# A change to a kernel

A Trainium2 kernel in Tile. Each change is traced through the code before it is run; then its result is given, and at the end why.

## The inputs

From the reference program:

~~~python
D_MODEL = 1024
BATCH = 1
SEQ = 256
DEPTH = 2
HEAD_DIM = 64
A_HEADS = 4
IDX_HEADS = 8
IDX_DIM = 64
DSA_TOPK_MAX = 256
DSA_IDX_SCALE = (IDX_HEADS ** -0.5) * (IDX_DIM ** -0.5)
B_HEADS = 4
MOBA_BLOCK = 256
MOBA_TOPK = 3
MOBA_Q_CHUNK = 64
C_HEADS = 8
Q_BLOCK = 128
D_FF = 2816
ROPE_THETA = 10000.0
RMS_EPS = 1e-6
A_WIDTH = A_HEADS * HEAD_DIM
B_WIDTH = B_HEADS * HEAD_DIM
C_WIDTH = C_HEADS * HEAD_DIM
MIX_WIDTH = A_WIDTH + B_WIDTH + C_WIDTH
IN_SIZES = (A_WIDTH, HEAD_DIM, HEAD_DIM, IDX_HEADS * IDX_DIM, IDX_DIM, IDX_HEADS,
            B_WIDTH, B_WIDTH, B_WIDTH,
            C_WIDTH, C_WIDTH, C_WIDTH, C_HEADS, C_WIDTH)
IN_WIDTH = sum(IN_SIZES)
kernel_name = "hybrid_dsa_moba_fox_macaron"
_drawn_inputs = setup_inputs
def setup_inputs(seed: int = 0) -> dict:
    key = jax.random.key(seed)
    ks = jax.random.split(key, 24)
    def w(k, shape, fan_in):
        return jax.random.normal(k, shape, jnp.float32) * (fan_in ** -0.5)
    def gain(k, shape):
        return 1.0 + 0.05 * jax.random.normal(k, shape, jnp.float32)
    return {
        "x": jax.random.normal(ks[0], (BATCH, SEQ, D_MODEL), jnp.float32),
        "ffn1_norm": gain(ks[1], (DEPTH, D_MODEL)),
        "ffn1_w_gate": w(ks[2], (DEPTH, D_MODEL, D_FF), D_MODEL),
        "ffn1_w_up": w(ks[3], (DEPTH, D_MODEL, D_FF), D_MODEL),
        "ffn1_w_down": w(ks[4], (DEPTH, D_FF, D_MODEL), D_FF),
        "mix_norm": gain(ks[5], (DEPTH, D_MODEL)),
        "w_in": w(ks[6], (DEPTH, D_MODEL, IN_WIDTH), D_MODEL),
        "forget_bias": jax.random.uniform(ks[7], (DEPTH, C_HEADS), jnp.float32, 1.0, 4.0),
        "a_q_norm": gain(ks[8], (DEPTH, HEAD_DIM)),
        "a_k_norm": gain(ks[9], (DEPTH, HEAD_DIM)),
        "b_q_norm": gain(ks[10], (DEPTH, HEAD_DIM)),
        "b_k_norm": gain(ks[11], (DEPTH, HEAD_DIM)),
        "c_q_norm": gain(ks[12], (DEPTH, HEAD_DIM)),
        "c_k_norm": gain(ks[13], (DEPTH, HEAD_DIM)),
        "w_out": w(ks[14], (DEPTH, MIX_WIDTH, D_MODEL), MIX_WIDTH),
        "ffn2_norm": gain(ks[15], (DEPTH, D_MODEL)),
        "ffn2_w_gate": w(ks[16], (DEPTH, D_MODEL, D_FF), D_MODEL),
        "ffn2_w_up": w(ks[17], (DEPTH, D_MODEL, D_FF), D_MODEL),
        "ffn2_w_down": w(ks[18], (DEPTH, D_FF, D_MODEL), D_FF),
    }
def setup_inputs(seed=0):
    import zlib
    import numpy as np
    out = dict(_drawn_inputs(seed))
    spreads = {}
    factors = {'a_q_norm': 6.051,
     'a_k_norm': 5.381,
     'b_q_norm': 6.539,
     'b_k_norm': 7.018,
     'c_q_norm': 6.051,
     'c_k_norm': 5.632}
    for name, (base, spread) in spreads.items():
        noise = np.random.default_rng([zlib.crc32(name.encode()), seed]).standard_normal(out[name].shape)
        drawn = base * np.exp(spread * noise) if base else spread * noise
        out[name] = __import__('jax').numpy.asarray(drawn.astype(out[name].dtype))
    for name, factor in factors.items():
        out[name] = (out[name] * factor).astype(out[name].dtype)
    return out
~~~

## The kernel

This version passes the check below. Parts that the changes do not touch are left out, as marked.

~~~python
import itertools
from contextlib import ExitStack
import numpy as np
import concourse.bass as bass
import concourse.tile as tile
from concourse import mybir
from concourse._compat import with_exitstack
F32 = mybir.dt.float32
F32R = mybir.dt.float32r
I32 = mybir.dt.int32
AF = mybir.ActivationFunctionType
ALU = mybir.AluOpType
AX = mybir.AxisListType
PSUM = bass.MemoryType.PSUM
P = 128
S = 256
D = 1024
KT = D // P
DFF = 2816
NF = DFF // P
DEPTH = 2
HD = 64
TOPK = 64
EPS = 1e-6
NEG = -1e30
IDX_SCALE = (8 ** -0.5) * (64 ** -0.5)
RSQRT_MAGIC = 1597463007.0 - (1 << 22) - (1 << 30)
RAW_BUFS = 5
SPLIT_BUFS = 8
HID_BUFS = 6
DOWN_LAG = 4
WARM = 6
BRIDGE = 3
P_BUFS = 4
EARLY = "Q S q m0 e0 m1 e1 m2 e2 b0 b1 m3 B0 B1 e3 j"
AC_ORDER = """
# ... lines 37 to 42 left out
B_TURN, A_ROPE, B_STEP, A_ROOT, A_TURN, SUMS_STEP, TOP_STEP, A_STEP = 18, 18, 20, 21.3, 28.5, 21, 15, 30
CHUNKS = [
# ... lines 45 to 53 left out
OUT_ORDER = [2, 3, 0, 1, 4, 5, 6, 7]
class Weights:
    def __init__(self, tc, raw_pool, split_pool):
        self.nc = tc.nc
        self.raw_pool, self.split_pool = raw_pool, split_pool
        self.raws, self.units = [], []
        self.raw_tiles, self.split_tiles, self.srcs = {}, {}, {}
        self.left = []
        self.by_hand = 0
        self.n_dma = self.n_raw_done = self.n_split = self.n_low = self.n_used = 0
    def add_raw(self, shape, parts):
        self.raws.append((shape, parts))
        self.left.append(0)
        return len(self.raws) - 1
    def add_unit(self, raw, view, n, shape):
        self.units.append((raw, view, n, shape))
        self.left[raw] += 1
    def issue(self):
        while self.n_dma < len(self.raws) and self.n_dma < self.n_raw_done + RAW_BUFS:
            shape, parts = self.raws[self.n_dma]
            n = shape[0] * shape[1]
            t = self.raw_pool.tile([P, 2048], F32, name="raw", tag="raw")
            self.raw_tiles[self.n_dma] = t[:, :n].rearrange("p (a b) -> p a b", a=shape[0])
            if self.n_dma >= self.by_hand:
                for i in range(len(parts)):
                    self.load(self.n_dma, i)
            self.n_dma += 1
    def load(self, raw, i):
        at, src = self.raws[raw][1][i]
        self.nc.sync.dma_start(self.raw_tiles[raw][at], src)
    def pump(self, count=1, low=None):
        for _ in range(count):
            if self.n_split - self.n_used >= SPLIT_BUFS - 1:
                return
            if self.n_split < len(self.units):
                self.high()
            if self.n_low < self.n_split - (self.n_split < len(self.units)):
                self.low(low)
    def high_tiles(self):
        raw, view, n, shape = self.units[self.n_split]
        src = view(self.raw_tiles[raw])
        h = self.split_pool.tile([P, 1024], F32R, name="wh", tag="wh")
        l = self.split_pool.tile([P, 1024], F32R, name="wl", tag="wl")
        hv = h[:, :n].rearrange("p (a b) -> p a b", a=shape)
        lv = l[:, :n].rearrange("p (a b) -> p a b", a=shape)
        self.split_tiles[self.n_split] = (hv, lv)
        self.srcs[self.n_split] = src
        self.n_split += 1
        return src, hv, lv
    def high(self):
        src, hv, _ = self.high_tiles()
        self.nc.scalar.copy(hv, src)
    def low(self, engine=None):
        hv, lv = self.split_tiles[self.n_low]
        (engine or self.nc.vector).tensor_tensor(lv, self.srcs[self.n_low], hv.bitcast(F32), op=ALU.subtract)
        self.low_done()
    def low_done(self):
        del self.srcs[self.n_low]
        raw = self.units[self.n_low][0]
        self.n_low += 1
        self.left[raw] -= 1
        if self.left[raw] == 0:
            self.n_raw_done += 1
            self.issue()
    def unit(self, i):
        assert self.n_low > i
        return self.split_tiles[i]
    def take(self):
        while self.n_low <= self.n_used:
            self.low()
        r = self.split_tiles.pop(self.n_used)
        self.n_used += 1
        return r
@with_exitstack
def kernel_body(ctx: ExitStack, tc: tile.TileContext, x, ffn1_norm, ffn1_w_gate, ffn1_w_up, ffn1_w_down,
# ... lines 129 to 131 left out
    cp = ctx.enter_context(tc.tile_pool(name="cp", bufs=1))
    raw_pool = ctx.enter_context(tc.tile_pool(name="raw", bufs=RAW_BUFS))
    split_pool = ctx.enter_context(tc.tile_pool(name="split", bufs=SPLIT_BUFS))
    xp = ctx.enter_context(tc.tile_pool(name="xp", bufs=1))
    hp = ctx.enter_context(tc.tile_pool(name="hp", bufs=HID_BUFS))
    tp = ctx.enter_context(tc.tile_pool(name="tp", bufs=9))
    sm = ctx.enter_context(tc.tile_pool(name="sm", bufs=4))
    at = ctx.enter_context(tc.tile_pool(name="at", bufs=1))
    pp = ctx.enter_context(tc.tile_pool(name="pp", bufs=4))
    psum = ctx.enter_context(tc.tile_pool(name="psum", bufs=4, space=PSUM))
    dp = ctx.enter_context(tc.tile_pool(name="dp", bufs=1, space=bass.MemoryType.DRAM))
    ctx.enter_context(tc.manual_schedule())
    V, A, G, T = nc.vector, nc.scalar, nc.gpsimd, nc.tensor
    def bank(tag):
        return psum.tile([P, 512], F32, name="ps_" + tag, tag=tag)
    def turn(ps, i, src):
        for e, b in enumerate(ps):
            r = slice(64 * e, 64 * e + 64)
            T.transpose(b[:, 64 * i:64 * i + 64], src[r], ident[r, r])
    def turned(ps, dst, copies):
        for e, copy in enumerate(copies):
            d = dst[..., 64 * e:64 * e + 64]
            n = 64
            for k in d.shape[1:-1]:
                n *= k
            src = ps[e][:, :n]
            if len(d.shape) == 3:
                src = src.rearrange("p (b j) -> p b j", j=64)
            else:
                src = src.rearrange("p (a b j) -> p a b j", a=d.shape[1], j=64)
            copy(d, src)
    def by_block(ap):
        return ap.rearrange("p h (t c) -> p (h t) c", c=P)
    def tmp(n):
        return tp.tile([P, 512], F32, name="tmp", tag="tmp")[:, :n]
    trunk = xp.tile([P, 2, D], F32, name="trunk")
    cst = cp.tile([P, 384], F32, name="cst")
    ident = cp.tile([P, P], F32, name="ident")
    rows, more_rows = tmp(P)[:16], tmp(P)[:32]
    gT = cp.tile([P, 48], F32, name="gT")
    def load_gains(to, g, eng):
        eng.dma_start(to, g.rearrange("l (k p) -> (l k) p", p=P))
    def turn_gains():
        ps = bank("gu")
        T.transpose(ps[:, :16], rows, ident[:16, :16])
        V.tensor_copy(gT[:, 0:16], ps[:, :16])
    ones = cp.tile([P, P], F32, name="ones")
    G.memset(ones, 1.0)
    minus_half = cp.tile([P, 32], F32, name="minus_half")
    G.memset(minus_half, -0.5)
    G.affine_select(out=ident, in_=ones, pattern=[[-1, P]], compare_op=ALU.is_equal, fill=0.0, base=0,
                    channel_multiplier=1)
    def load_x(mp):
        cols = slice(256 * mp, 256 * mp + 256)
        nc.sync.dma_start(trunk[:, :, cols], x[0].rearrange("(t p) d -> p t d", p=P)[:, :, cols])
    load_x(0)
    load_gains(rows, ffn1_norm, nc.scalar)
    A.activation(tmp(P), ones, AF.Exp)
    def head_gains(l):
        gb = at.tile([P, 4, HD], F32, name="gb", tag="sg")
        for i, g in enumerate((a_q_norm, a_k_norm, b_q_norm, b_k_norm)):
            nc.sync.dma_start(gb[:, i], bass.AP(tensor=g.tensor, offset=g.offset + l * HD, ap=[[0, P], [1, HD]]))
        return gb
    W = Weights(tc, raw_pool, split_pool)
    def add_ffn(wg, wu, wd, first=False):
        gsrc, usrc, dsrc = (w.rearrange("(k p) c -> p k c", p=P) for w in (wg, wu, wd))
        rid = {}
        def half(kind, i):
            j = i // 2
            if (kind, j) not in rid:
                if kind == "d":
                    rid[kind, j] = W.add_raw((2, D), [(np.s_[:], dsrc[:, 2 * j:2 * j + 2, :])])
                else:
                    src = gsrc if kind == "g" else usrc
                    src = src[:, :, 256 * j:256 * j + 256]
                    cuts = [np.s_[:]]
                    if first and j < 2:
                        cuts = ([np.s_[:, 0:2], np.s_[:, 2:4], np.s_[:, 4:8]],
                                [np.s_[:, :, 0:P], np.s_[:, :, P:2 * P]])[j]
                    rid[kind, j] = W.add_raw((KT, 256), [(c, src[c]) for c in cuts])
            o = i % 2
            if kind == "d":
                W.add_unit(rid[kind, j], lambda r, o=o: r[:, o:o + 1, :], D, 1)
            elif first and j == 0:
                W.add_unit(rid[kind, j], lambda r, o=o: r[:, 4 * o:4 * o + 4], D, 4)
            else:
                W.add_unit(rid[kind, j], lambda r, o=o: r[:, :, o * P:(o + 1) * P], D, KT)
        for f in range(NF):
            half("g", f)
            half("u", f)
            if f == NF - 1:
                half("d", f - 1 - DOWN_LAG)
            if DOWN_LAG <= f != NF - 2:
                half("d", f - DOWN_LAG)
        for k in range(NF - DOWN_LAG, NF):
            half("d", k)
    def add_mixer(wi, wo):
        isrc = wi.rearrange("(k p) c -> p k c", p=P)
        osrc = wo.rearrange("(k p) c -> p k c", p=P)
        for _, cols in CHUNKS:
            n = sum(c[1] for c in cols)
            for hf in range(2):
                r = W.add_raw((4, n), [(np.s_[:, :, o:o + w], isrc[:, 4 * hf:4 * hf + 4, c:c + w])
                                       for c, w, o in cols])
                for i in range(2):
                    W.add_unit(r, lambda r, i=i: r[:, 2 * i:2 * i + 2, :], 2 * n, 2)
        for j in range(0, 8, 2):
            k0 = OUT_ORDER[j]
            r = W.add_raw((2, D), [(np.s_[:], osrc[:, k0:k0 + 2, :])])
            for i in range(2):
                W.add_unit(r, lambda r, i=i: r[:, i:i + 1, :], D, 1)
    for l in range(DEPTH):
        add_ffn(ffn1_w_gate[l], ffn1_w_up[l], ffn1_w_down[l], l == 0)
        add_mixer(w_in[l], w_out[l])
        add_ffn(ffn2_w_gate[l], ffn2_w_up[l], ffn2_w_down[l])
    W.by_hand = 4
# ... lines 248 to 264 left out
    W.issue()
    fb = cp.tile([P, DEPTH, 8], F32, name="fb")
    gc = cp.tile([P, 2, DEPTH], F32, name="gc")
    def load_small():
        nc.sync.dma_start(cst, const)
        nc.sync.dma_start(fb, bass.AP(tensor=forget_bias.tensor, offset=forget_bias.offset,
                                      ap=[[0, P], [8, DEPTH], [1, 8]]))
        for i, g in enumerate((c_q_norm, c_k_norm)):
            for e in range(2):
                nc.sync.dma_start(gc[HD * e:HD * (e + 1), i], g.rearrange("l d -> d l"))
    future = cst[:, 0:P]
    cs = cst[:, P:3 * P].rearrange("p (t c) -> p t c", t=2)
    causal = cp.tile([P, 3 * P], F32, name="causal")
    cqa = [at.tile([P, 8, HD], F32, name=f"cqa{t}", tag=f"cqa{t}") for t in range(2)]
    cka = [at.tile([P, 8, HD], F32, name=f"cka{t}", tag=f"cka{t}") for t in range(2)]
    va = [at.tile([P, 8, HD], F32, name=f"va{t}", tag=f"va{t}") for t in range(2)]
    lf = at.tile([P, 2, 8], F32, name="lf", tag="lf")
    sums_of = dp.tile([8, S], F32, name="sums_of")
    vA = [at.tile([P, HD], F32, name=f"vA{t}", tag=f"vA{t}") for t in range(2)]
    vB = [at.tile([P, 4, HD], F32, name=f"vB{t}", tag=f"vB{t}") for t in range(2)]
    def mm(o, l, r, start, stop):
        T.matmul(o, l, r, start=start, stop=stop, skip_group_check=True)
    def mm3(o, lhs, rhs, start, stop):
        mm(o, lhs[0], rhs[0], start, False)
        mm(o, lhs[0], rhs[1], False, False)
        mm(o, lhs[1], rhs[0], False, stop)
    def rsqrt(dst, src, per, n, tag):
        y = sm.tile([P, 32], F32, name="y_" + tag, tag="y_" + tag, bufs=1)[:, :n]
        V.tensor_scalar(dst, src, per, EPS, op0=ALU.mult, op1=ALU.add)
        G.tensor_tensor(y, dst, minus_half[:, :n], op=ALU.pow)
        return y
    class Norm:
        def __init__(self, which, l):
            self.col = 16 * which + 8 * l
            self.x = xp.tile([P, KT, 2, S], F32R, name="xhl", tag="xhl")
            self.h, self.l = self.x[:, :, 0], self.x[:, :, 1]
            self.ss = sm.tile([P, 4], F32, name="ss4", tag="ss4")
        def high(self, m, src):
            A.activation(self.h[:, m], src, AF.Copy, scale=gT[:, self.col + m:self.col + m + 1])
        def low(self, m, src):
            V.scalar_tensor_tensor(self.l[:, m], src, gT[:, self.col + m:self.col + m + 1],
                                   self.h[:, m].bitcast(F32), op0=ALU.mult, op1=ALU.subtract)
        def turn(self, mp):
            ps = bank("acc").rearrange("p (m s) -> p m s", m=2)
            for t in range(2):
                for i in range(2):
                    T.transpose(ps[:, i, t * P:(t + 1) * P], trunk[:, t, (2 * mp + i) * P:(2 * mp + i + 1) * P], ident)
            return ps
        def half(self, c):
            ps = [self.turn(2 * c + i) for i in range(2)]
            srcs = [(4 * c + i, ps[i // 2][:, i % 2]) for i in range(4)]
            for m, src in srcs:
                self.high(m, src)
            for m, src in srcs:
                self.low(m, src)
            for t in range(2):
                self.squares(t, c)
        def squares(self, t, c):
            A.activation(tmp(512), trunk[:, t, 512 * c:512 * c + 512], AF.Square,
                         accum_out=self.ss[:, 2 * c + t:2 * c + t + 1])
        def sums(self):
            a = sm.tile([P, 2], F32, name="msq", tag="msq")
            V.tensor_tensor(a, self.ss[:, 0:2], self.ss[:, 2:4], op=ALU.add)
            self.r = rsqrt(a, a, 1.0 / D, 2, "n")
        def broadcast(self, more=False):
            ps = bank("acc")
            for t in range(2):
                T.transpose(ps[:, t * P:(t + 1) * P], self.r[:, t:t + 1].to_broadcast([P, P]), ident)
            if more:
                T.transpose(ps[:, S:S + 32], more_rows, ident[:32, :32])
            self.rb = xp.tile([P, S], F32, name="rb", tag="rb")
            A.copy(self.rb, ps[:, :S])
            if more:
                A.copy(gT[:, 16:48], ps[:, S:S + 32])
    def tokens(o, q, hid, w, start, stop, cols=slice(0, 512)):
        t, c = q % 2, q // 2
        mm3(o, [h[:, t * P:(t + 1) * P] for h in hid], [v[:, 0, 512 * c + cols.start:512 * c + cols.stop] for v in w],
            start, stop)
    def residual(q, ps, factor, cols=slice(0, 512)):
        t, c = q % 2, q // 2
        d = trunk[:, t, 512 * c + cols.start:512 * c + cols.stop]
        V.scalar_tensor_tensor(d, ps, factor, d, op0=ALU.mult, op1=ALU.add)
        return d
    def ffn(norm, nxt, aside=None, first=False):
        hid = {}
        def down(k):
            w = W.take()
            for q in range(4):
                tokens(acc[q], q, hid[k], w, k == 0, False)
            del hid[k]
        def finish(ks):
            ws = [(k, W.take()) for k in ks]
            dst = out[0].rearrange("(t p) d -> p t d", p=P)
            for q in range(4):
                for c in ((0, 512),) if q < 3 else ((0, 256), (256, 512)):
                    c = slice(*c)
                    o = bank("gu")[:, :S] if c.start else acc[q][:, c]
                    if c.start:
                        residual(q, acc[q][:, c], 0.25, c)
                    for k, w in ws:
                        tokens(o, q, hid[k], w, c.start > 0 and k == ks[0], k == ks[-1], c)
                    d = residual(q, o, 0.25, c)
                    at = 512 * (q // 2) + c.start
                    nc.sync.dma_start(dst[:, q % 2, at:at + c.stop - c.start], d)
        class Pair:
            def __init__(self, ws=None):
                self.ws = ws or [[[v[:, k] for k in range(KT)] for v in W.take()] for _ in range(2)]
                self.ps = [bank("gu").rearrange("p (a b) -> p a b", a=2) for _ in range(2)]
            def wide(self, ks):
                for w, ps in zip(self.ws, self.ps):
                    for k in ks:
                        mm(ps, w[0][k], norm.x[:, k], k == 0, False)
            def narrow(self, ks):
                for w, ps in zip(self.ws, self.ps):
                    for k in ks:
                        mm(ps[:, 0], w[1][k], norm.h[:, k], False, k == KT - 1)
            def swapped(self, between):
                for w, ps in zip(self.ws, self.ps):
                    for k in range(KT):
                        mm(ps[:, 0], w[1][k], norm.h[:, k], k == 0, False)
                between()
                for w, ps in zip(self.ws, self.ps):
                    for k in range(KT):
                        mm(ps, w[0][k], norm.x[:, k], False, k == KT - 1)
                return self.ps
            def both(self, ks=range(KT)):
                self.wide(ks)
                self.narrow(ks)
                return self.ps
        def summed(ps):
            o = tmp(S)
            A.copy(o, ps[:, 1])
            V.tensor_tensor(o, ps[:, 0], o, op=ALU.add)
            return o
        def gated(t_):
            V.tensor_tensor(t_, t_, norm.rb, op=ALU.mult)
            th = tmp(S)
            A.activation(th, t_, AF.Tanh, scale=0.5)
            return t_, th
        def hidden(f, t_, th, u, pumps=1):
            late = f >= NF - 2
            V.tensor_tensor(t_, u, t_, op=ALU.mult)
            hh = hp.tile([P, S], F32R, name="hh", tag="hh")
            hl = hp.tile([P, S], F32R, name="hl", tag="hl")
            (V.tensor_copy if late else A.copy)(hh, t_)
            if not late:
                W.pump(pumps)
            V.tensor_tensor(hl, t_, hh.bitcast(F32), op=ALU.subtract)
            if late:
                W.pump(pumps)
            hid[f] = (hh, hl)
        def silu(t_, th):
            V.scalar_tensor_tensor(t_, th, 1.0, t_, op0=ALU.add, op1=ALU.mult)
            V.tensor_tensor(t_, t_, norm.rb, op=ALU.mult)
        def opening():
            low = [W.high_tiles() for _ in range(2)]
            p0, p1 = (Pair([[[v[:, k, f * P:(f + 1) * P] for k in range(4)] for v in (h, l)] for _, h, l in low])
                      for f in range(2))
            def split(i, m, high, E):
                src, h, l = low[i]
                ks = slice(2 * m, 2 * m + 2)
                high(h[:, ks], src[:, ks])
                E.tensor_tensor(l[:, ks], src[:, ks], h[:, ks].bitcast(F32), op=ALU.subtract)
            def wide(i, k):
                for p in (p0, p1):
                    mm(p.ps[i], p.ws[i][0][k], norm.x[:, k], k == 0, False)
            def narrow(i, k):
                for p in (p0, p1):
                    mm(p.ps[i][:, 0], p.ws[i][1][k], norm.h[:, k], False, False)
            def turn(mp):
                ps = []
                for m in (2 * mp, 2 * mp + 1):
                    ps.append(bank("acc")[:, :S])
                    for t in range(2):
                        T.transpose(ps[-1][:, t * P:(t + 1) * P], trunk[:, t, m * P:(m + 1) * P], ident)
                return ps
            def parts(mp, ps):
                for i in range(2):
                    norm.high(2 * mp + i, ps[i])
                for i in range(2):
                    norm.low(2 * mp + i, ps[i])
            def squares(c):
                for t in range(2):
                    norm.squares(t, c)
            xT = turn(0)
            warm_up(BRIDGE)
            for m in range(2):
# ... lines 452 to 457 left out
                if m:
                    xT = turn(2)
                for k in ks:
                    narrow(0, k)
                if m:
                    squares(0)
                    parts(2, xT)
                xT = turn(2 * m + 1)
                for k in ks:
                    wide(1, k)
# ... lines 468 to 470 left out
            for _ in range(2):
                W.low_done()
                W.take()
            src, h, _ = W.high_tiles()
            G.tensor_copy(h, src)
# ... lines 476 to 478 left out
            squares(1)
            high = [W.take() for _ in range(2)]
            for f, p in enumerate((p0, p1)):
                for w, u in zip(p.ws, high):
                    for part, v in zip(w, u):
                        part.extend(v[:, k, f * P:(f + 1) * P] for k in range(4))
            return p0, p1
        lo, hi = range(KT // 2), range(KT // 2, KT)
        if first:
            p0, p1 = opening()
        else:
            p0, p1 = Pair(), Pair()
            p0.wide(lo)
            norm.half(1)
            p0.narrow(lo)
            p1.both(lo)
        W.pump()
        norm.sums()
        (g0, u0), (g1, u1) = p0.both(hi), p1.ps
        W.pump()
        g0, u0 = summed(g0), summed(u0)
        W.pump()
        p1.wide(hi)
        norm.broadcast(first)
        p1.narrow(hi)
        W.pump()
        t_, th = gated(g0)
        if not first:
            W.pump()
        silu(t_, th)
        hidden(0, t_, th, u0, int(not first))
        acc = [bank("acc") for _ in range(4)]
        for f in range(1, NF):
            last = f == NF - 1
            def lagging():
                if DOWN_LAG <= f != NF - 2:
                    down(f - DOWN_LAG - last)
            if f == 1:
                g, u = g1, u1
            elif f % 2:
                g, u = Pair().swapped(lagging)
            else:
                p = Pair()
                p.wide(range(KT))
                lagging()
                p.narrow(range(KT))
                g, u = p.ps
            if last:
                W.pump()
            low_first = first and f == 1
            g = summed(g)
            if low_first:
                W.low()
            if not last:
                u = summed(u)
            t_, th = gated(g)
            if last:
                W.low()
                down(f - DOWN_LAG)
            else:
                if low_first:
                    W.high()
                else:
                    W.pump()
                if f == 1:
                    lagging()
                if f >= DOWN_LAG:
                    W.pump()
            silu(t_, th)
            hidden(f, t_, th, summed(u) if last else u, 3 if last else 1 + (first and f in (2, 3)))
            if f == 4 and first:
                load_small()
            if f == 8 and aside:
                aside()
        ks = list(range(NF - DOWN_LAG, NF))
        return tail(acc, hid, ks, 0.25, nxt) if nxt else finish(ks)
    def tail(acc, rhs, ks, factor, make_norm):
        nxt = make_norm()
        ws = dict(zip(ks, [W.take() for _ in ks]))
        for q in range(4):
            for k in ks:
                tokens(acc[q], q, rhs[k], ws[k], False, k == ks[-1])
            residual(q, acc[q], factor)
            if q == 2:
                nxt.half(0)
        W.pump()
        return nxt
    tab = at.tile([P, 4, 2, 2, HD], F32, name="tab")
    gq = at.tile([P, HD], F32, name="gq")
    def mixer_tables(l):
        gb = head_gains(l)
        for i in range(4):
            g = gb[:, i]
            if i % 2 == 0:
                G.tensor_scalar(gq, g, HD ** -0.5, None, op0=ALU.mult)
                g = gq
            gs = g[:, None, :].to_broadcast([P, 2, HD])
            G.tensor_tensor(tab[:, i, 0], cs[:, :, 0:64], gs, op=ALU.mult)
            G.tensor_tensor(tab[:, i, 1, :, 0:32], cs[:, :, 64:96], gs[:, :, 32:64], op=ALU.mult)
            G.tensor_tensor(tab[:, i, 1, :, 32:64], cs[:, :, 96:128], gs[:, :, 0:32], op=ALU.mult)
    def mixer(l, norm, nxt):
        side, count = [], itertools.count()
        step = [0]
        def at_step(n, fn):
            side.append((n, next(count), fn))
        def run_side():
            due = sorted(x for x in side if x[0] <= step[0])
            for x in due:
                x[2]()
            side[:] = [x for x in side if x[0] > step[0]]
        def heads(ap, n):
            return ap.rearrange("p (h d) -> p h d", h=n)
        def rope(x, ta, tb, E=G):
            n = x.shape[1]
            bc = lambda a: a[:, None, :].to_broadcast([P, n, a.shape[1]])
            b = tp.tile([P, S], F32, name="swapped", tag="swapped", bufs=2)
            b = heads(b[:, :n * HD], n)
            G.tensor_tensor(b[:, :, 0:32], x[:, :, 32:64], bc(tb[:, 0:32]), op=ALU.mult)
            G.tensor_tensor(b[:, :, 32:64], x[:, :, 0:32], bc(tb[:, 32:64]), op=ALU.mult)
            E.tensor_tensor(x, x, bc(ta), op=ALU.mult)
            E.tensor_tensor(x, x, b, op=ALU.add)
        def scale_heads(dst, x, rs):
            n = dst.shape[1]
            wide = x.to_broadcast([P, n, HD]) if x.shape[1] < n else x
            G.tensor_tensor(dst, wide, rs[:, :, None].to_broadcast([P, n, HD]), op=ALU.mult)
        def squares(ps, t, n):
            sq = tmp(64 * n)
            A.activation(sq, ps, AF.Square, scale=norm.r[:, t:t + 1])
            return heads(sq, n)
        def square_sums(ss, sq):
            V.tensor_reduce(ss, sq, axis=AX.X, op=ALU.add)
        def head_rs(ss, n, tag):
            return rsqrt(ss, ss, 1.0 / HD, n, tag)
        def minus(rs, n, tag):
            m = sm.tile([P, 32], F32, name="minus_" + tag, tag="minus_" + tag, bufs=1)[:, :n]
            G.tensor_scalar(m, rs, -1.0, None, op0=ALU.mult)
            return m
        def evac(dst, ps, t, scale=None):
            A.activation(dst, ps, AF.Copy, scale=norm.r[:, t:t + 1])
        def pairs_T(dst, *xs):
            ps = [bank("acc") for _ in range(2)]
            i = itertools.count()
            for x in xs:
                for j in range(0, x[0].shape[1], P):
                    for t in range(2):
                        turn(ps, next(i), x[t][:, j:j + P])
            turned(ps, by_block(dst), (A.copy, A.copy))
        def products(bs, cols, q, k, start):
            for e, b in enumerate(bs):
                rows_ = slice(HD * e, HD * (e + 1))
                mm(b[:, cols], q[rows_], k[rows_], start, True)
        st = {}
        def post_iq(ps):
            rot = [[hp.tile([P, S], F32, name="iqr", tag="hl") for _ in range(2)] for t in range(2)]
            for t in range(2):
                for jj in range(2):
                    evac(rot[t][jj], ps[t][:, jj * S:(jj + 1) * S], t)
                    rope(heads(rot[t][jj], 4), cs[:, t, 0:64], cs[:, t, 64:128], V)
            def turn_iq():
                st["iqT"] = at.tile([P, 4, S], F32, name="iqT", tag="kT")
                pairs_T(st["iqT"], *[[rot[t][jj] for t in range(2)] for jj in range(2)])
            at_step(9, turn_iq)
        def post_ib(ps):
            ss = sm.tile([P, 2, 4], F32, name="ssbq", tag="ss")
            st["iw"] = at.tile([P, 2, 8], F32, name="iw", tag="iw")
            fg = at.tile([P, 2, 8], F32, name="fg", tag="fg")
            la = at.tile([P, 2, 8], F32, name="la", tag="la")
            small = [at.tile([P, 80], F32, name=f"ix{t}", tag=f"ix{t}") for t in range(2)]
            rot = [hp.tile([P, S], F32, name="bqr", tag="hl") for _ in range(2)]
            ikd = [at.tile([P, 2, HD], F32, name=f"ikd{t}", tag=f"kd{t}") for t in range(2)]
# ... lines 649 to 651 left out
            for t in range(2):
                x = small[t][:, None, 0:64]
                rope(x, cs[:, t, 0:64], cs[:, t, 64:128], V)
                V.tensor_copy(ikd[t], x.to_broadcast([P, 2, HD]))
                V.tensor_tensor(fg[:, t], small[t][:, 72:80], fb[:, l], op=ALU.add)
                V.tensor_scalar(st["iw"][:, t], small[t][:, 64:72], IDX_SCALE, None, op0=ALU.mult)
            sq = []
            for t in range(2):
                evac(rot[t], ps[t][:, 72:328], t)
                sq.append(squares(ps[t][:, 72:328], t, 4))
                rope(heads(rot[t], 4), tab[:, 2, 0, t], tab[:, 2, 1, t])
            def bq_norm():
                for t in range(2):
                    square_sums(ss[:, t], sq[t])
                st["rb"] = minus(head_rs(ss.rearrange("p t h -> p (t h)"), 8, "bq"), 8, "b")
            at_step(9, bq_norm)
            st["bq"] = rot
            def log_sigmoid():
                A.activation(la, fg, AF.Abs)
                A.activation(la, la, AF.Exp, scale=-1.0)
                A.activation(la, la, AF.Ln, bias=1.0)
                A.activation(small[0][:, 0:1], ones[:, 0:1], AF.Exp)
            at_step(SUMS_STEP - 3, log_sigmoid)
            def forget():
                V.scalar_tensor_tensor(lf, fg, 0.0, la, op0=ALU.min, op1=ALU.subtract)
            at_step(SUMS_STEP - 2, forget)
            st["ikT"] = at.tile([P, 1, S], F32, name="ikT", tag="qs")
            def turn_ik():
                ps = bank("acc")[:, :S]
                for t in range(2):
                    T.transpose(ps[:, t * P:(t + 1) * P], ikd[t].rearrange("p a b -> p (a b)"), ident)
                A.copy(st["ikT"][:, 0], ps)
            at_step(10, turn_ik)
            def index(t):
                n = P * (t + 1)
                per = 4 // (t + 1)
                bs = [[bank("acc") for _ in range(2)] for _ in range(t + 1)]
                for j in range(4):
                    i = j % per
                    products(bs[j // per], slice(i * n, (i + 1) * n), st["iqT"][:, j, t * P:(t + 1) * P],
                             st["ikT"][:, 0, :n], i == 0)
                sc = st["score"][t]
                for g, pair in enumerate(bs):
                    rl = [tmp(512) for _ in pair]
                    for r, b in zip(rl, pair):
# ... lines 697 to 702 left out
            def index_begin():
                st["score"] = [at.tile([P, P * (t + 1)], F32, name=f"score{t}", tag=f"score{t}") for t in range(2)]
                st["cmask"] = [causal[:, 0:P], causal[:, P:]]
            at_step(10, index_begin)
            at_step(11, lambda: index(1))
            at_step(B_TURN - 0.1, lambda: index(0))
            def topk(t):
                m8 = sm.tile([P, 8], F32, name="m8", tag="m8")
                V.max(out=m8, in_=st["score"][t])
                V.match_replace(out=st["score"][t], in_to_replace=m8, in_values=st["score"][t], imm_value=-3e38)
            def amask():
                am = at.tile([P, 3 * P], F32, name="amask", tag="amask")
                V.tensor_scalar(am[:, P:2 * P], st["score"][1][:, 0:P], -2e38, None, op0=ALU.is_gt)
                for t in range(2):
                    V.scalar_tensor_tensor(am[:, 2 * t * P:(2 * t + 1) * P], st["score"][t][:, t * P:(t + 1) * P],
                                           -2e38, future, op0=ALU.is_gt, op1=ALU.max)
                V.tensor_scalar(am, am, NEG, None, op0=ALU.mult)
                st["amask"] = am
            for r in range(TOPK // 8):
                at_step(TOP_STEP + 2 * r, lambda: topk(1))
                at_step(TOP_STEP + 4 + 1.4 * r, lambda: topk(0))
            at_step(A_STEP - 0.5, amask)
            def cumsum():
                b = bank("acc")[:8, :S]
                for t in range(2):
                    T.transpose(b[:, t * P:(t + 1) * P], lf[:, t], ident)
                st["sums"] = tmp(S)[:8]
                V.tensor_tensor_scan(st["sums"], ones[:8, 0:1].to_broadcast([8, S]), b, 0.0, op0=ALU.mult,
                                     op1=ALU.subtract)
            def sums_out():
                nc.sync.dma_start(sums_of, st["sums"])
            def sums_in():
                low, high = (at.tile([P, 4, 2, P], F32, name="later" + k, tag=k) for k in ("kT", "later"))
                first = tab.rearrange("p a b t d -> p (a b t d)").rearrange("p (h c) -> p h c", c=P)
                st["later"], st["first"] = (low, high), first
                src = sums_of
                for dst, h, n in ((first, 0, P), (low, 0, S), (high, 4, S)):
                    to = dst.rearrange("p h b c -> p h (b c)") if n == S else dst
                    k = to.shape[1]
                    nc.sync.dma_start(to, bass.AP(tensor=src.tensor, offset=src.offset + h * S,
                                                    ap=[[0, P], [S, k], [1, n]]))
# ... lines 744 to 748 left out
        def causal_part(i):
            x = st["first"][:, 2 * i:2 * i + 4] if i % 2 == 0 else st["later"][i // 2][:, :, 1]
            (V if i > 1 else G).tensor_tensor(x, x, causal[:, None, 0:P].to_broadcast([P, 4, P]), op=ALU.add)
        def post_a(ps):
            ss = sm.tile([P, 2, 5], F32, name="ssa", tag="ss")
            rot = [hp.tile([P, S], F32, name="aqr", tag="hl") for _ in range(2)]
            ak = [at.tile([P, 1, HD], F32, name=f"ak{t}", tag=f"ak{t}") for t in range(2)]
            akd = [at.tile([P, 2, HD], F32, name=f"akd{t}", tag=f"kd{t}") for t in range(2)]
# ... lines 757 to 762 left out
            def a_rope(t):
                rope(heads(rot[t], 4), tab[:, 0, 0, t], tab[:, 0, 1, t])
                rope(ak[t], tab[:, 1, 0, t], tab[:, 1, 1, t])
            for t in range(2):
                at_step(A_ROPE + t, lambda t=t: a_rope(t))
            def a_norm():
                for t in range(2):
                    square_sums(ss[:, t], sq[t])
                rs = head_rs(ss.rearrange("p t h -> p (t h)"), 10, "a")
                for t in range(2):
                    scale_heads(akd[t], ak[t], rs[:, 5 * t + 4:5 * t + 5])
                st["ra"] = minus(rs, 10, "a")
            at_step(A_ROOT, a_norm)
            def a_turn():
                st["aT"] = at.tile([P, 3, S], F32, name="aT", tag="qs")
                for dst, xs in ((st["aT"][:, 0:2], [[r[:, P * j:P * (j + 1)] for r in rot] for j in range(2)]),
                                (st["aT"][:, 2:3], [[d.rearrange("p a b -> p (a b)") for d in akd]])):
                    ps = bank("acc")[:, :S * len(xs)]
                    for j, x in enumerate(xs):
                        for t in range(2):
                            T.transpose(ps[:, S * j + P * t:S * j + P * (t + 1)], x[t], ident)
                    A.copy(dst, ps.rearrange("p (j s) -> p j s", s=S))
            at_step(A_TURN, a_turn)
        def post_b(ps):
            ss = sm.tile([P, 2, 4], F32, name="ssbk", tag="ss")
            rot = [hp.tile([P, S], F32, name="bkr", tag="hl") for _ in range(2)]
# ... lines 789 to 794 left out
            def bk_norm():
                for t in range(2):
                    square_sums(ss[:, t], sq[t])
                rs = head_rs(ss.rearrange("p t h -> p (t h)"), 8, "bk")
                for t in range(2):
                    x = heads(rot[t], 4)
                    scale_heads(x, x, rs[:, 4 * t:4 * t + 4])
            def bk_turn():
                st["bT"] = at.tile([P, 4, S], F32, name="bT", tag="kT")
                pairs_T(st["bT"], st["bq"], rot)
            at_step(13, bk_norm)
            at_step(B_TURN, bk_turn)
            def qk_b(kind, h):
                return st["bT"][:, h // 2], st["bT"][:, 2 + h // 2]
            st["B"] = run_heads([("B", h) for h in range(4)], qk_b, lambda i, fn: at_step(B_STEP + i, fn))
        c_ss = at.tile([P, 2, 2, 8], F32, name="c_ss", tag="c_ss")
        def c_sums(i, dst, ps, when):
            sq = []
            for t in range(2):
                evac(dst[t], heads(ps[t], 8), t)
                sq.append(squares(ps[t], t, 8))
            def sums():
                for t in range(2):
                    square_sums(c_ss[:, i, t], sq[t])
                rs = head_rs(c_ss[:, i].rearrange("p t h -> p (t h)"), 16, "ck" if i == 0 else "cq")
                for t in range(2):
                    scale_heads(dst[t], dst[t], rs[:, 8 * t:8 * t + 8])
            at_step(when, sums)
        def post_ck(ps):
            c_sums(0, cka, ps, 20.3)
        def post_cq(ps):
            c_sums(1, cqa, ps, 25)
        def post_cv(ps):
            for t in range(2):
                evac(va[t], heads(ps[t], 8), t)
        def post_cg(ps):
            st["cg"] = ps
        def half_root():
            st["hr"] = sm.tile([P, 2], F32, name="hr", tag="hr")
            V.tensor_scalar(st["hr"], norm.r, 0.5, None, op0=ALU.mult)
        at_step(5, half_root)
        def tanh():
            ps, hr = st.pop("cg"), st["hr"]
            sg = at.tile([P, 2, 512], F32, name="sg", tag="sg")
            for t in range(2):
                A.activation(sg[:, t], ps[t], AF.Tanh, scale=hr[:, t:t + 1])
            st["sg"] = sg
        def run_heads(hs, qk, emit=None):
# ... lines 843 to 846 left out
            def scores(p):
                kind, h = hs[2 * p]
                q, k = qk(kind, h)
                pair = bs[2 * p], bs[2 * p + 1] = [bank("gu" if kind == "C" or kind == "A" and p else "acc") for _ in range(2)]
                for cols, qs, ks in blocks:
                    products(pair, cols, q[:, qs], k[:, ks], cols.start == 0)
            def masks(i):
# ... lines 854 to 861 left out
                nm = sm.tile([P, 2], F32, name="nm", tag="nm")
# ... lines 863 to 870 left out
            def exps(i):
                s, nm = pj[i]
                p = pp.tile([P, 3 * P], F32, name="p", tag="p", bufs=P_BUFS)
                if i // 2 not in sums:
                    sums[i // 2] = sm.tile([P, 2, 2], F32, name="sums", tag="ri")
                for t, c in enumerate((slice(0, P), slice(P, 3 * P))):
                    A.activation(p[:, c], s[:, c], AF.Exp, bias=nm[:, t:t + 1], scale=-1.0,
                                 accum_out=sums[i // 2][:, t, i % 2:i % 2 + 1])
                pj[i] = p
            def roots(p):
                r = sums[p]
                V.reciprocal(r, r)
                if p in divided:
                    return
                wide[p] = tmp(S).rearrange("p (t e d) -> p t e d", t=2, e=2)
                (G if emit else V).tensor_copy(wide[p], r[:, :, :, None].to_broadcast([P, 2, 2, HD]))
            def divide(i, eng=A):
                for t, c in enumerate((slice(0, P), slice(P, 3 * P))):
                    x, r = pj[i][:, c], sums[i // 2][:, t, i % 2:i % 2 + 1]
                    if eng is A:
                        A.activation(x, x, AF.Copy, scale=r)
                    else:
                        eng.tensor_scalar(x, x, r, None, op0=ALU.mult)
            def flip(p, ps=None):
                ps = flipped[p] = ps or [bank(tag) for _ in range(2)]
                for e in range(2):
                    x = pj.pop(2 * p + e)
                    for j in range(3):
                        turn(ps, 3 * e + j, x[:, j * P:(j + 1) * P])
                if p in wide:
                    r = wide.pop(p).rearrange("p t e d -> p t (e d)")
                    for t in range(2):
                        turn(ps, 6 + t, r[:, t])
            def spread(p):
                both = pp.tile([P, 8, P], F32, name="pT", tag="pT", bufs=2)
# ... lines 906 to 916 left out
            def values(p):
                kind, h = hs[2 * p]
                b = op[p] = bank(tag)[:, :S]
                ds = pt.pop(p)
                for t in range(2):
                    qs = slice(t * P, S)
                    for j, d in enumerate(ds):
                        v = vA[t] if kind == "A" else (vB if kind == "B" else va)[t][:, h + j]
                        mm(b[HD * j:HD * (j + 1), qs], v, d[:, 2 * t * P:2 * P + t * P], t == 0, t == 1)
            def outT(p):
# ... lines 927 to 933 left out
                if k < 6:
                    hh = hp.tile([P, S], F32R, name="oh", tag="hh")
                    hl = hp.tile([P, S], F32R, name="ol", tag="hl")
                else:
                    both = tp.tile([P, 512], F32R, name="ohl", tag="tmp")
# ... lines 939 to 944 left out
            def low(p):
                hl, o, hh, eng = high.pop(p)
                eng.tensor_tensor(hl, o, hh.bitcast(F32), op=ALU.subtract)
# ... lines 948 to 955 left out
        def qk_ac(kind, h):
            if kind == "A":
                return st["aT"][:, h // 2], st["aT"][:, 2]
            return late_sb[:, 0, h // 2], late_sb[:, 1, h // 2]
        hs = [("A", h) for h in range(4)] + [("C", h) for h in range(8)]
        scores, masks, exps, roots, divide, flip, spread, values, outT = run_heads(hs, qk_ac)
        def both_scores(_):
            for fn in (scores, st["B"][0]):
                for p in range(2):
                    fn(p)
        todo = dict(S=both_scores, D=divide, d=lambda i: divide(i, V), s=scores, m=masks, e=exps, n=roots, F=flip, y=spread, v=values, o=outT,
                    Q=lambda _: W.high(), q=lambda _: W.high(), j=lambda _: W.low(),
                    b=lambda p: st["B"][1](p), B=lambda p: st["B"][2](p), T=lambda _: tanh(), w=causal_part)
        def do(text):
            for word in text.split():
                todo[word[0]](int(word[1:] or 0))
# ... lines 972 to 998 left out
        acc = [bank("acc") for _ in range(4)]
        late_sb = xp.tile([P, 3, 4, S], F32, name="cT", tag="xhl")
        st["gate"] = late_sb[:, 2]
        after = {}
        first = W.n_used
        def left(j):
            for q in range(2):
                tokens(acc[q], q, oT[OUT_ORDER[j]], W.unit(first + j), j == 0, j == 7)
        def right(j):
            w = W.take()
            for q in range(2, 4):
                tokens(acc[q], q, oT[OUT_ORDER[j]], w, j == 0, j == 7)
        def last_right(q):
            if q == 2:
                after["units"] = [W.take() for _ in range(3)]
            for j, w in zip(range(5, 8), after["units"]):
                tokens(acc[q], q, oT[OUT_ORDER[j]], w, False, j == 7)
            residual(q, acc[q], 1.0)
        def c_T(g):
            for i, src in enumerate((cqa, cka)):
                flat = [x.rearrange("p h d -> p (h d)") for x in src]
                for j in range(2):
                    for t in range(2):
                        turn(acc[2:], 4 * i + 2 * j + t, flat[t][:, (2 * g + j) * P:(2 * g + j + 1) * P])
        def c_out(g):
            for i in range(2):
                d = late_sb[:, i, 2 * g:2 * g + 2].rearrange("p h (t c) -> p (h t) c", c=P)
                for e in range(2):
                    to = d[..., HD * e:HD * (e + 1)]
                    src = acc[2 + e][:, S * i:S * (i + 1)].rearrange("p (b j) -> p b j", j=HD)
                    if i:
                        (A.copy if e else V.tensor_copy)(to, src)
                    elif e:
                        A.activation(to, src, AF.Copy, scale=gc[:, 0, l:l + 1])
                    else:
                        V.tensor_scalar(to, src, gc[:, 0, l:l + 1], None, op0=ALU.mult)
        def gate_T(_):
            for j in range(4):
                for t in range(2):
                    turn(acc[2:], 2 * j + t, st["sg"][:, t, j * P:(j + 1) * P])
        def gate_out(_):
            turned(acc[2:], by_block(late_sb[:, 2]),
                   (lambda d, src: V.tensor_scalar(d, src, 0.5, 0.5, op0=ALU.mult, op1=ALU.add),
                    lambda d, src: A.activation(d, src, AF.Copy, bias=0.5, scale=0.5)))
        def residuals(_):
            for q in range(2):
                residual(q, acc[q], 1.0)
            after["norm"] = nxt()
        def norm_T(_):
            after["ps"] = [after["norm"].turn(i) for i in range(2)]
        def norm_out(_):
            n, ps = after["norm"], after["ps"]
            for m in range(4):
                n.high(m, ps[m // 2][:, m % 2])
            for m in range(4):
                n.low(m, ps[m // 2][:, m % 2])
            for t in range(2):
                n.squares(t, 0)
# ... lines 1057 to 1061 left out
    def before_mixer(l):
        if l == 0:
            V.memset(causal[:, P:2 * P], 0.0)
            for t in range(2):
                V.tensor_scalar(causal[:, 2 * t * P:(2 * t + 1) * P], future, NEG, None, op0=ALU.mult)
            V.tensor_tensor(gc[:, 0], gc[:, 0], gc[:, 1], op=ALU.mult)
            V.tensor_scalar(gc[:, 0], gc[:, 0], HD ** -0.5, None, op0=ALU.mult)
        mixer_tables(l)
    warm = bank("gu")
    def warm_up(n, begin=False):
        for i in range(n):
            mm(warm[:, :P], ones, ones, begin and i == 0, i == n - 1)
# ... lines 1074 to 1080 left out
_INS = ["x", "ffn1_norm", "ffn1_w_gate", "ffn1_w_up", "ffn1_w_down", "mix_norm", "w_in", "forget_bias",
        "a_q_norm", "a_k_norm", "b_q_norm", "b_k_norm", "c_q_norm", "c_k_norm", "w_out",
        "ffn2_norm", "ffn2_w_gate", "ffn2_w_up", "ffn2_w_down"]
def _constants(np):
    inv = (1.0 / np.power(10000.0, np.arange(0, HD, 2, dtype=np.float64) / HD)).astype(np.float32)
    ang = np.arange(S, dtype=np.float32)[:, None] * inv[None, :]
    c, s = np.cos(ang), np.sin(ang)
    rot = np.concatenate([c, c, -s, s], axis=1).astype(np.float32).reshape(2, P, P)
    i = np.arange(P)
    return np.ascontiguousarray(np.concatenate([i[None, :] > i[:, None], rot[0], rot[1]], axis=1), dtype=np.float32)
def kernel(**inputs):
# ... lines 1092 to 1096 left out
    for name in _INS + ["const"]:
        a = _constants(np) if name == "const" else np.ascontiguousarray(inputs[name])
        arrays[f"in_{name}_dram"] = a
        args.append(nc.dram_tensor(f"in_{name}_dram", a.shape, mybir.dt.from_np(a.dtype),
                                   kind="ExternalInput").ap())
    args.append(nc.dram_tensor("out_0_dram", (1, S, D), F32, kind="ExternalOutput").ap())
# ... lines 1103 to 1107 left out
~~~

## The check

Each version is built for the chip and then run in the instruction-level simulator with its race detector on. The run must end, and the outputs must be finite and agree with the reference within bounds. A version can fail by a data race, a semaphore race, a deadlock, NaN or inf, wrong values, a read of memory that it has not written, or a refusal by the build. The simulator fills memory that was never written with NaN and refuses most reads of bytes that still belong to an earlier tile. Tile gives a tile its slot at its first write; tiles of one tag take their slots in the order in which the code first writes them, while other ready work may be reordered; a deadlock over slots is found when the kernel is built.

## Change 1, to the kernel above

~~~diff
--- before.py
+++ after.py
@@ -283,7 +283,11 @@
     vA = [at.tile([P, HD], F32, name=f"vA{t}", tag=f"vA{t}") for t in range(2)]
     vB = [at.tile([P, 4, HD], F32, name=f"vB{t}", tag=f"vB{t}") for t in range(2)]
     def mm(o, l, r, start, stop):
-        T.matmul(o, l, r, start=start, stop=stop, skip_group_check=True)
+        return T.matmul(o, l, r, start=start, stop=stop, skip_group_check=True)
+    def after(ins, before):
+        tc.add_manual_dep(ins.ins, before.ins.name,
+                          mybir.DependencyInfo(mybir.DependencyClass.Sync, mybir.DependencyReason.DATA),
+                          reason="the two row halves write one bank in turn")
     def mm3(o, lhs, rhs, start, stop):
         mm(o, lhs[0], rhs[0], start, False)
         mm(o, lhs[0], rhs[1], False, False)
@@ -347,11 +351,29 @@
         return d
     def ffn(norm, nxt, aside=None, first=False):
         hid = {}
+        class Down:
+            def __init__(self, k):
+                self.k, self.w = k, W.take()
+            def phase(self, n):
+                k, ins = self.k, [None, None]
+                for i in range(2):
+                    for j, (a, b) in enumerate(((0, 0), (0, 1), (1, 0))):
+                        for e in range(2):
+                            q = i + 2 * ((e + k + n) % 2)
+                            t, c = q % 2, q // 2
+                            r = slice(64 * e, 64 * e + 64)
+                            ins[e] = mm(acc[q], hid[k][a][r, t * P:(t + 1) * P],
+                                        self.w[b][r, 0, 512 * c:512 * c + 512], k == 0 and n == 0 and j == 0, False)
+                            if n and i == 0 and j == 0:
+                                after(ins[e], written[1 - e])
+                written[:] = ins
+                if n:
+                    del hid[k]
+        written = [None, None]
         def down(k):
-            w = W.take()
-            for q in range(4):
-                tokens(acc[q], q, hid[k], w, k == 0, False)
-            del hid[k]
+            d = Down(k)
+            d.phase(0)
+            d.phase(1)
         def finish(ks):
             ws = [(k, W.take()) for k in ks]
             dst = out[0].rearrange("(t p) d -> p t d", p=P)
@@ -510,18 +532,24 @@
         acc = [bank("acc") for _ in range(4)]
         for f in range(1, NF):
             last = f == NF - 1
-            def lagging():
+            lag = f - DOWN_LAG - last
+            behind = []
+            def lagging(n):
                 if DOWN_LAG <= f != NF - 2:
-                    down(f - DOWN_LAG - last)
+                    if n == 0:
+                        behind.append(Down(lag))
+                    behind[0].phase(n)
             if f == 1:
                 g, u = g1, u1
             elif f % 2:
-                g, u = Pair().swapped(lagging)
+                g, u = Pair().swapped(lambda: lagging(0))
+                lagging(1)
             else:
                 p = Pair()
                 p.wide(range(KT))
-                lagging()
+                lagging(0)
                 p.narrow(range(KT))
+                lagging(1)
                 g, u = p.ps
             if last:
                 W.pump()
@@ -540,8 +568,6 @@
                     W.high()
                 else:
                     W.pump()
-                if f == 1:
-                    lagging()
                 if f >= DOWN_LAG:
                     W.pump()
             silu(t_, th)
~~~

### Trace

1. The hunks.
- Hunk 1: `mm` returns the matmul. New `after(ins, before)` records a `Sync` dependency through `tc.add_manual_dep`. No buffer is touched.
- Hunk 2: new class `Down` and list `written`. Each down product is cut into two K=64 halves (`e` = 0, 1; partitions 0-63 and 64-127 of `hid[k]` and `self.w`). The writes go to `acc[0..3]`, tag "acc", `[128, 512]` fp32, one bank each. `down` runs phase 0, then phase 1.
- Hunk 3: `lagging(n)` creates `Down(lag)` at n=0 and runs one phase per call, around the gate/up matmuls on the "gu" banks.
- Hunk 4: the `if f == 1: lagging()` call goes.

2. Hunk 4. At f=1, `DOWN_LAG <= f` is 4 <= 1, false, so the call did nothing. No instruction or wait leaves with it.

3. Name clash: `mixer` has `after = {}`. It is local to `mixer`, while `Down.phase` resolves `after` in `kernel_body`. `written` and `acc` are assigned in `ffn` before the first `phase` call at f=4. Both resolve correctly.

4. Order of `W.take()`. `Down.__init__` takes at `lagging(0)`, where the old `down` took. For f=4..19, lag = f-4 = 0..15. f=20 is skipped by `!= NF - 2`. At f=21, lag = 21-4-1 = 16, then `down(17)`. `tail` or `finish` takes 18..21. This matches the unit order g, u, d in `add_ffn`.

5. Split slot lifetime. The unit is counted as used at `lagging(0)` and read until `lagging(1)`. Between them stand only `p.narrow` or the second loop of `swapped`, with no `W.pump()`. No new "wh"/"wl" tile is first written in that window. `hid[k]` is deleted in phase 1, before `hidden(f)` allocates. Slot pressure on `SPLIT_BUFS` and `HID_BUFS` is unchanged, so no slot cycle arises.

6. Coverage. q = i + 2·((e+k+n)%2).
- k=0, n=0: i=0 gives e0→acc0, e1→acc2; i=1 gives e0→acc1, e1→acc3.
- k=0, n=1: e0→acc2, e1→acc0; then e0→acc3, e1→acc1.
- k=1, n=0: e0→acc2, e1→acc0; e0→acc3, e1→acc1, the same mapping as k=0, n=1.
- k=17, n=0: e0→acc2/acc3; n=1: e0→acc0/acc1.
Each bank receives both halves and all three (a, b) terms for each k, with t = q%2, c = q//2 as in `tokens`. The sums are complete.

7. Start flags. `k == 0 and n == 0 and j == 0` fires for (i,e) = (0,0), (0,1), (1,0), (1,1), on acc0, acc2, acc1, acc3: once per bank, on its first write, over all 128 partitions and 512 columns. Later writes add. The stale bits are cleared correctly.

8. Operands. lhsT is `[64, 128]`, rhs `[64, 512]`, both starting at partition 0 or both at 64, output at partition 0. The Trainium skill, "TensorE: Matmul & The Clock Gate", asks that the tile row match the operands' start partition, at 0/32/64/96. That holds. On float32r operands in a 64-row tile at row 64, the Trainium skill does not say; this remains a build risk.

9. The hazard. The Trainium skill, "PSUM — Partial Sum Buffer", states that two row tiles writing one bank and quadrant together collide and that software must synchronise them. Tile gives two TensorE writes queue order only, so each change of row half on a bank needs examination. Within one phase, e0 and e1 always differ in (e+k+n)%2, so they sit two banks apart. Each bank sees one row half per phase.

10. Phase 0 to phase 1 of one k: every bank changes half. Does anything order them? At n=1, i=0, j=0: `after(ins[e], written[1 - e])`. For k=0, the e0 write into acc2 waits for `written[1]`, the last e1 matmul of phase 0 (i=1, j=2, acc3), which is also the last matmul of that phase. The e1 write into acc0 waits for `written[0]`, the last e0 matmul (acc1). The earlier writers of acc2 and acc0 precede those two. The tensor engine page cited in step 8 states that matmuls start and end in program order, so completion of the last implies the earlier ones. The i=1 writes (e0→acc3, e1→acc1) follow the waiting matmuls in the queue and start after them. The waits point backwards in program order, so they form no cycle. `written[:] = ins` is set at the end of phase 0, so neither entry is `None`. This transition is closed, also for the back-to-back `down(17)`.

11. Phase 1 of k to phase 0 of k+1: (e+k+1)%2 is equal for both, so each bank keeps its row half. Queue order suffices. At f=21: phase 1 of 16 has e0→(17%2=1)→acc2/3, and phase 0 of 17 has the same. Phase 1 of 15 to phase 0 of 16 across the skipped f=20 matches too.

12. Neighbours. The `wide`, `narrow` and `swapped` matmuls write "gu" banks, never `acc`. The first writes of k=0 into fresh `acc` tiles get Tile's release waits on earlier users of those slots.

13. The last transition: phase 1 of k=17 into the full-K matmuls of `tail` or `finish`. Phase 1 ends with e0→acc1 and e1→acc3, earlier e0→acc0 and e1→acc2. Then `tokens(acc[0], ...)` writes acc0 with 128 rows, and no `after` covers it. Can it overlap a half write of the same bank? acc0 and acc1 were last written by e0. A K=128 matmul uses rows 0-63 as well, so it conflicts in row group with e0 and follows it in order. acc2 and acc3 were last written by e1, rows 64-127, also shared. Further, `tail` and `finish` issue q=0 first with k=18..21; k=21 needs `hid[21]`, written by `V.tensor_copy` and `V.tensor_tensor` in `hidden(21)`. That gives a wait on VectorE, not on the halves. acc2 is reached only after 24 full matmuls. The tiles overlap in rows rather than being disjoint row tiles, and in-order completion holds. How the detector classes a 128-row write after a 64-row write is not printed.

14. Precision. The same products are summed in fp32 in another order; the change is rounding-sized.

15. Weighing. Coverage, flags, weight order and slots all close. The riskiest new access is the row-half swap on `acc[q]` between phases, closed by `after(ins[e], written[1 - e])` and in-order matmul completion. Remaining risks, in order met: a build refusal of float32r half tiles or of the manual dependency, then a detector report on the i=1 writes or on step 13. None is shown by the printed lines. A pass is forecast.

Verdict before the run: it passes the check (chance of passing: 62 in 100).

### Result

The version failed with a data race.

~~~text
PsumBankConflict: PSUM bank conflict (core 0): PE WRITE(ps_acc_344) and the earlier PE WRITE(ps_acc_344) both use PSUM bank 6, partitions 0-31, and nothing orders them: the earlier instruction is PE instruction #179 and engine PE is only synchronized with PE instructions through #125. PSUM collision: two Tensor Engine matmuls from different row tiles (stationary operands at SBUF partitions 64 and 0, tiling mode 64x128) write the same PSUM bank quadrant (partitions 0-127 and 0-127) without ordering. The PE array runs different row tiles of one tiling mode concurrently; on trn2 this is NRT error 1004 (PSUM_COLLISION) at 4 or more fp32 columns per matmul and silently wrong sums at 1-2 columns.
Prior Instruction I-521 :  PE Matmult out=[dt.float32@ps_acc_344_set:[[512, 128], [1, 512]]] in=[dt.float32r@wh_415_set+66048:[[1024, 64], [1, 512]], dt.float32r@hl_339_set+16384:[[256, 64], [1, 128]]] start_tensor_calc=False stop_tensor_calc=False tile_size=(64, 128) tile_position=(64, 0) 
Current Instruction I-544 :  PE Matmult out=[dt.float32@ps_acc_344_set:[[512, 128], [1, 512]]] in=[dt.float32r@wh_415_set+512:[[1024, 64], [1, 512]], dt.float32r@hh_338_set:[[256, 64], [1, 128]]] start_tensor_calc=False stop_tensor_calc=False tile_size=(64, 128) tile_position=(0, 0) 
~~~

## Trying a fix

Both matmuls write `acc[2]` for k=0. I-521 reads `wh` at 66048 = 64·1024 + 512 and `hl` at 64·256: phase 0, i=0, e=1, j=2. I-544 reads `wh` at 512 and `hh` at 0: phase 1, i=0, e=0, j=0. Six matmuls of i=1 and sixteen of `narrow` stand between them. `after(ins[e], written[1 - e])` names a later e=1 matmul, yet PE is synchronized only through #125, below #179: the same-engine manual edge supplied no completion wait. Each phase swap, also in `down(17)`, needs one through another engine, or an explicit drain. VectorE reads of the banks that e=1 wrote supply it: each read waits for the last writer, and phase 1 starts each i by writing that bank. The partner e=0 writer is earlier in the queue.

~~~diff
--- before.py
+++ after.py
@@ -285,8 +285,4 @@
     def mm(o, l, r, start, stop):
         return T.matmul(o, l, r, start=start, stop=stop, skip_group_check=True)
-    def after(ins, before):
-        tc.add_manual_dep(ins.ins, before.ins.name,
-                          mybir.DependencyInfo(mybir.DependencyClass.Sync, mybir.DependencyReason.DATA),
-                          reason="the two row halves write one bank in turn")
     def mm3(o, lhs, rhs, start, stop):
         mm(o, lhs[0], rhs[0], start, False)
@@ -356,5 +352,5 @@
                 self.k, self.w = k, W.take()
             def phase(self, n):
-                k, ins = self.k, [None, None]
+                k = self.k
                 for i in range(2):
                     for j, (a, b) in enumerate(((0, 0), (0, 1), (1, 0))):
@@ -363,12 +359,12 @@
                             t, c = q % 2, q // 2
                             r = slice(64 * e, 64 * e + 64)
-                            ins[e] = mm(acc[q], hid[k][a][r, t * P:(t + 1) * P],
-                                        self.w[b][r, 0, 512 * c:512 * c + 512], k == 0 and n == 0 and j == 0, False)
-                            if n and i == 0 and j == 0:
-                                after(ins[e], written[1 - e])
-                written[:] = ins
+                            mm(acc[q], hid[k][a][r, t * P:(t + 1) * P],
+                               self.w[b][r, 0, 512 * c:512 * c + 512], k == 0 and n == 0 and j == 0, False)
                 if n:
                     del hid[k]
-        written = [None, None]
+                else:
+                    seen = sm.tile([P, 2], F32, name="seen", tag="msq")
+                    for i in range(2):
+                        V.tensor_copy(seen[:, i:i + 1], acc[i + 2 * ((k + 1) % 2)][:, 0:1])
         def down(k):
             d = Down(k)
~~~

Each swap now has a PE to VectorE to PE chain made of ordinary data dependencies. The read columns are already written, and `finish` also reads unstopped columns of `acc[3]`. The `msq` tag has the same [P, 2] shape and its old tiles are dead after `sums`, so no space is added. All waits point backwards, which excludes a cycle. The remaining risk is the change from 64-row to 128-row matmuls in `tail` and `finish`; the message names only row tiles of one tiling mode. Chance of passing: 84 in 100.

The patched version passed the check.

The pass confirms that the VectorE reads order the row-half swap for the check; no chip run was made. The patch cures the fault, since the PE to VectorE to PE chain is real ordering, and the change keeps its row halves, `down(17)` included. Each i of phase 1 now starts only after VectorE's read. The check reports no other fault in the patched version, and the two reads were not tested apart.

## Why change 1 failed

The deciding rule, in the message and in the Trainium skill, "PSUM — Partial Sum Buffer": different row tiles of one tiling mode that write one bank quadrant need software synchronisation, and the queue order that Tile leaves between two TensorE accesses is not that. The original `down` had no row halves.

Chip harm is unsettled: such collisions are real, but the Trainium skill, "TensorE: Matmul & The Clock Gate", has matmuls start and end in order, and 22 matmuls separate this pair; not run.

The trace in hindsight. Step 10 went wrong: "the e0 write into acc2 waits for `written[1]`" and "This transition is closed, also for the back-to-back `down(17)`". It assumed that a manual `Sync` edge between two TensorE instructions becomes a semaphore wait. Step 9 had just stated "Tile gives two TensorE writes queue order only"; both arguments of `after` are results of `mm`. The in-order completion argument needs a real wait to stand on. `down(17)` rests on the same edge, so it was likely open too; not run.

Step 15 repeated the error in "closed by `after(ins[e], written[1 - e])` and in-order matmul completion", and so it forecast a pass. It placed the detector risk on the i=1 writes and on step 13; the report is on the i=0 write that carries the edge. The bank mappings and the count of 24 recount correctly. The float32r half tiles of step 8 built. The patched version keeps the half-to-full transition of step 13 and passes the check.

To carry over. When a change splits a matmul into row tiles that write one PSUM bank in turn, check that each swap of row half is ordered by a real wait or an explicit drain. A `tc.add_manual_dep` edge with a matmul at both ends gave none here, while a VectorE read of the bank between the two halves did.
